# A change to a kernel

A Trainium2 kernel in raw Bass. Each change is traced through the code before it is run; then its result is given, and at the end why.

## The inputs

From the reference program:

~~~python
D_MODEL = 1024
BATCH = 1
SEQ = 256
DEPTH = 2
D_MIX = D_MODEL
HG_HEADS = 4
HG_DK = 128
HG_DV = 128
HG_W = HG_HEADS * HG_DV
HG_CHUNK = 64
NSA_HEADS = 8
NSA_KV_HEADS = 2
NSA_DH = 64
NSA_G = NSA_HEADS // NSA_KV_HEADS
NSA_W = NSA_HEADS * NSA_DH
KV_W = NSA_KV_HEADS * NSA_DH
CMP_BLOCK = 32
CMP_STRIDE = 16
CMP_HIDDEN = 128
SLC_BLOCK = 64
SLC_TOPK = 16
SLC_Q_BLOCK = 64
WINDOW = 512
Q_BLOCK = 128
FORCE_SCORE = 1e4
ROPE_THETA = 500000.0
ROPE_DIM = NSA_DH // 4
PLE_DIM = 256
RMS_EPS = 1e-6
IN_SPLITS = (HG_W,) * 5 + (NSA_W,) + (KV_W,) * 6 + (3 * NSA_HEADS, NSA_W)
IN_COLS = 5 * HG_W + NSA_W + 6 * KV_W + 3 * NSA_HEADS + NSA_W
N_EVEN = (DEPTH + 1) // 2
N_ODD = DEPTH // 2
LRU_WIDTH = D_MODEL // 2
LRU_HEADS = 8
LRU_HEAD_DIM = LRU_WIDTH // LRU_HEADS
LRU_CONV = 4
LRU_C = 8.0
LRU_MIN_RAD = 0.9
LRU_MAX_RAD = 0.999
SC_WIDTH = D_MODEL // 2
SC_CONV = 3
EVEN_IN = 2 * LRU_WIDTH + 3 * SC_WIDTH
SGU_WIDTH = D_MODEL // 2
SGU_HEADS = 8
CHUNK = 128
FOX_HEADS = 8
def setup_inputs(seed=0):
    out = dict(first_inputs(seed))
    for name, value in second_inputs(seed + 1).items():
        if name != "x":
            out[name + "_2"] = value
    return out
def setup_inputs(seed=0):
    import zlib
    import numpy as np
    out = dict(_drawn_inputs(seed))
    spreads = {}
    factors = {'hgrn_onorm_g': 4.602,
     'nsa_qnorm_g': 8.0,
     'nsa_knorm_g': 8.0,
     'cmp_pe': 4.902,
     'ple_norm_g': 5.378,
     'lru_ba_2': 8.0,
     'lru_bx_2': 5.257,
     'sgu_norm_2': 5.59,
     'fox_bf_2': 4.945,
     'sgu_b_2': 2.892}
    for name, (base, spread) in spreads.items():
        noise = np.random.default_rng([zlib.crc32(name.encode()), seed]).standard_normal(out[name].shape)
        drawn = base * np.exp(spread * noise) if base else spread * noise
        out[name] = __import__('jax').numpy.asarray(drawn.astype(out[name].dtype))
    for name, factor in factors.items():
        out[name] = (out[name] * factor).astype(out[name].dtype)
    return out
~~~

## The kernel

This version passes the check below. Parts that the changes do not touch are left out, as marked.

~~~python
from contextlib import ExitStack
import numpy as np
import concourse.bass as bass
from concourse import mybir
P = 128
T = 256
NT = T // P
D = 1024
ND = D // P
DEPTH = 2
HALF = 512
NH4 = HALF // P
# ... lines 13 to 21 left out
SLOTS = 3
PANEL = 2048
# ... lines 24 to 61 left out
    at = 0
# ... lines 63 to 117 left out
    def put(key, src, c0, n, split=True):
# ... lines 119 to 134 left out
LOADS, LOAD_NO, SPLIT_NO = panel_plan()
LANDED = []
# ... lines 137 to 140 left out
def build(nc, a, out):
    fills = {}
    bank_fills = [0] * 8
    with ExitStack() as ctx:
        def sb(name, cols, dt=F32):
            return ctx.enter_context(nc.sbuf_tensor(name, [P, cols], dt))
        sems = {}
        def sem(name):
            if name not in sems:
                sems[name] = ctx.enter_context(nc.semaphore(name))
            return sems[name]
        PS = ctx.enter_context(nc.psum_tensor("ps", [P, 4096], F32))
        ps = [PS[:, 512 * b:512 * (b + 1)] for b in range(8)]
        psum_full = [sem(f"psum_full{b}") for b in range(8)]
        psum_free = [sem(f"psum_free{b}") for b in range(8)]
        panel_landed = [sem(f"panel_landed{s}") for s in range(SLOTS)]
# ... lines 157 to 161 left out
        def v3(t, n, off=0):
            w = t.shape[1] - off
            return t[:, off:off + w].rearrange("p (n w) -> p n w", n=n)
        H = sb("residual", ND * T)
        XH, XL = sb("input_high", ND * T, F32R), sb("input_low", ND * T, F32R)
        SQ = sb("squares", ND * T)
        RAW = sb("panels", SLOTS * PANEL)
        HI, LO = sb("panels_high", SLOTS * PANEL, F32R), sb("panels_low", SLOTS * PANEL, F32R)
        Y = UW = XF = SQ
# ... lines 171 to 184 left out
        AD = sb("decay_diag", 1024)
# ... lines 186 to 203 left out
        SC = sb("cmp_scores", 256)
        SS = sb("small", 256)
        PCT = sb("cmp_probs_t", 256)
        VCB = sb("cmp_values", 512)
        HID = sb("cmp_hidden", 64)
        HIDV = sb("cmp_hidden_rep", P)
        KC = sb("cmp_k", 64)
        KCZ = sb("cmp_k_padded", 64)
# ... lines 212 to 217 stand in the diff
        raw, high_slots, low_slots = ([t[:, s * PANEL:(s + 1) * PANEL] for s in range(SLOTS)] for t in (RAW, HI, LO))
        def const(name):
            at, n = CONST_COLS[name]
            return CN[:, at:at + n]
        def vec(name, n=0, m=1):
            at = VEC_AT[name] + n
            return VC[:, at:at + m]
        h3, xf3, sq3, xh3, xl3 = (v3(t, ND) for t in (H, XF, SQ, XH, XL))
        ident = const("ident")
# ... lines 227 to 229 left out
        ad = AD[:, :].rearrange("p (h n t) -> p h n t", h=4, n=NT)
        ac = v3(AC, 4)
        vh = v3(VH, NT)
# ... lines 233 to 239 left out
        at = 0
# ... lines 241 to 248 left out
        vrows = v3(QN, 8)
        FINAL, OUT, TS = UK[:, :], KZ, SS[:, 0:8]
        def panel_size(n):
            name, l, *r = LOADS[n][0]
            return {"vv0": NKH * VV, "vv1": NKH * VV, "ff": ND * 8}.get(name, PANEL)
# ... lines 254 to 256 left out
        def free(name):
            return psum_free[fills[name][0]]
# ... lines 259 to 261 left out
        def bank(name):
            return ps[fills[name][0]]
# ... lines 264 to 286 left out
        sq_ready, sq_folded = sem("squares_ready"), sem("squares_folded")
# ... lines 288 to 305 left out
        kc_ready = sem("cmp_k_ready")
        cmp_shift_ready, cmp_exp_ready, cp_ready = (sem("cmp_shifted_ready"), sem("cmp_exp_ready"),
                                                    sem("cmp_probs_ready"))
        nmax_ready = sem("neg_max_ready")
        exps_ready = sem("exps_ready")
        p_ready = sem("probs_ready")
        sig_ready, gate_tanh_ready = sem("gate_sigmoids_ready"), sem("gate_tanh_ready")
# ... lines 313 to 318 stand in the diff
        down_done, half_done = sem("ffn_down_done"), sem("half_by_token_done")
        out_stored = sem("out_stored")
        gain_landed, token_out = sem("final_gain_landed"), sem("out_by_token_ready")
        token_squares, token_squares_added = sem("out_squares_ready"), sem("out_squares_added")
        token_rinv = sem("out_rinv_ready")
        dve_step, act_step = sem("vector_step"), sem("scalar_step")
        BF = sb("forget_bias", 1)
        glu = [v3(t, 4) for t in (SG, HZ)]
        ones, head_ones = const("ones"), const("head_ones")
# ... lines 328 to 331 left out
        unscaled_no = {n: i for i, n in enumerate(gains)}
# ... lines 333 to 336 left out
        ul, uh = ([U[:, (s * ND + c) * T:(s * ND + c + 1) * T] for c in range(ND)] for s in range(2))
        first_up = v3(KQ, 4)
        GH, GL = sb("ffn_hidden_high", 1024, F32R), sb("ffn_hidden_low", 1024, F32R)
        hidden = [v3(VH[:, par * 512:(par + 1) * 512], 2) for par in range(2)]
        gh3, gl3 = ([v3(t[:, par * 512:(par + 1) * 512], 2) for par in range(2)] for t in (GH, GL))
        block = ctx.enter_context(nc.Block())
        @block.tensor
        def _(pe):
# ... lines 345 to 352 left out
            def done(name, ins):
                order_of[name] = len(order_of)
                ins.then_inc(psum_full[fills[name][0]], 1)
                last_done[0] = name
            next_split = [SLOTS]
# ... lines 358 to 360 left out
            def freed(key, when, place):
                panel_free[key] = when
                while next_split[0] < len(SPLIT_KEYS):
                    q = next_split[0]
                    n = LOAD_NO[SPLIT_KEYS[q]]
# ... lines 366 to 372 left out
            def landed(key):
                n = LOAD_NO[key]
                pe.wait_ge(panel_landed[n % SLOTS], LANDED[n])
            def split(key):
                pe.wait_ge(low_ready, SPLIT_NO[key] + 1)
            def raw_panel(key, nk=ND, n=512):
                return raw[LOAD_NO[key] % SLOTS][:, 0:nk * n].rearrange("p (k n) -> p k n", k=nk)
# ... lines 380 to 395 left out
            def small_chunk(dst, w3, col, x3, nk=ND, m=P):
                for k in range(nk):
                    ins = pe.matmul(dst, w3[:, k, col:col + m], x3[:, k, :], start=(k == 0), stop=(k == nk - 1))
                return ins
# ... lines 400 to 414 left out
            def first_two(names, b, keys, nidx, sum_bank=0, sum_at=None):
                x = [(uh[k], ul[k]) if nidx in gains else (xh3[:, k, :], xl3[:, k, :]) for k in range(ND)]
                for i in range(2):
# ... lines 418 to 420 left out
                    for k in range(ND):
# ... lines 422 to 427 left out
                        for j in range(2):
                            ins = product3(ps[b[i]][:, j * T:(j + 1) * T],
                                           [t[:, k, j * P:(j + 1) * P] for t in parts(keys[i])],
                                           x[k], k == 0 and j == 0, True, skip_group_check=True)
                    if names:
                        done(names[i], ins)
# ... lines 434 to 436 left out
            def tokens(names, b, keys, cols=HALF, between=None):
                for n in range(NT):
                    begin(names[n], b + n)
                for h, key in enumerate(keys):
                    split(key)
                    for n in range(NT):
                        ins = by_token(ps[b + n][:, 0:cols], parts(key, NKH, cols), n, h)
                        if h == 1:
                            done(names[n], ins)
# ... lines 446 to 453 left out
            def norm_sum(nidx, b=0, quarters=range(4)):
                for g in quarters:
                    if g == 0:
                        begin(f"ms{nidx}", b)
                    pe.wait_ge(sq_ready, 4 * nidx + g + 1)
                    for c in (2 * g, 2 * g + 1):
                        ins = pe.matmul(ps[b][:, 0:T], ones, sq3[:, c, :], start=(c == 0), stop=(c == ND - 1))
                    if g == 3:
                        done(f"ms{nidx}", ins)
# ... lines 463 to 471 stand in the diff
            pe.wait_ge(const_landed, 16)
            pe.wait_ge(x_landed, 32)
            for g in range(4):
                begin(f"x{g}", g)
                for j in range(4):
                    c, n = 2 * g + j // 2, j % 2
                    ins = pe.transpose(ps[g][:, j * P:(j + 1) * P], xt[:, n, c * P:(c + 1) * P], ident)
                done(f"x{g}", ins)
            def scores(tag, u, q, keys, forget=None):
# ... lines 481 to 483 left out
                for n in range(NT):
                    w, c = (n + 1) * P, n * P
                    for r in range(2):
                        h = slice(64 * r, 64 * r + 64)
                        pe.matmul(ps[b[r]][:, c:c + w], q[h, n * P:(n + 1) * P], keys[h, r, 0:w],
                                  start=(n == 0), stop=True, tile_position=(64 * r, 0), skip_group_check=True)
                for r in range(2):
                    diagonal = ps[b[r]][:, 0:512].rearrange("p (n s) -> p n s", n=2)[:, :, 0:P]
                    ins = pe.matmul(diagonal, IDB[:, :], NGB[:, :].unsqueeze(1).to_broadcast([P, 2, P]),
                                    start=False, stop=True, skip_group_check=True)
                    if forget is None:
                        done(f"{tag}S{r}_{u}", ins)
                if forget is not None:
# ... lines 497 to 503 stand in the diff
                bb = pidx % 2
                pe.wait_ge(p_ready, pidx + 1)
                begin(f"{tag}A{u}", 6)
                for r in range(2):
                    pe.transpose(ps[6][:, r * T:r * T + P], probs[bb][0][:, r, :], ident)
                    ins = pe.transpose(ps[6][:, r * T + P:(r + 1) * T], probs[bb][1][:, r, 0:P], ident)
                done(f"{tag}A{u}", ins)
                begin(f"{tag}B{u}", 7)
                for r in range(2):
                    ins = pe.transpose(ps[7][:, r * P:(r + 1) * P], probs[bb][1][:, r, P:T], ident)
                done(f"{tag}B{u}", ins)
            def values(tag, u, pidx, vals, o, start, close=None):
# ... lines 516 to 518 left out
                for r in range(2):
                    pe.matmul(o[64 * r:64 * r + 64, :], vals(0, r), pt_lo[bb][:, r, :],
                              start=start, stop=True, skip_group_check=True)
                    ins = pe.matmul(o[64 * r:64 * r + 64, P:T], vals(1, r), pt_hi[bb][:, r, :],
                                    start=False, stop=True, skip_group_check=True)
                if close:
                    done(close, ins)
            def output(tag, l):
                for g in range(4):
# ... lines 528 to 530 left out
                    for ks in (range(0, 4), range(4, ND)):
                        for j in range(2):
                            for k in ks:
                                if g == 0:
                                    pe.wait_ge(y_ready, 4 * l + k // 2 + 1)
                                ins = product3(ps[b][:, j * T:(j + 1) * T],
                                               [t[:, k, j * P:(j + 1) * P] for t in parts(key)],
                                               tuple(t[:, k * T:(k + 1) * T] for t in ((GH, GL) if k < 4 else (XH, XL))),
                                               k == 0 and j == 0, True, skip_group_check=True)
                    done(f"{tag}{g}", ins)
# ... lines 541 to 545 left out
            for g in range((NVT + 3) // 4):
                begin(f"vec{g}", 4 + g)
                for j in range(min(4, NVT - 4 * g)):
                    r = min(P, NVEC - (4 * g + j) * P)
                    ins = pe.transpose(ps[4 + g][:, j * P:j * P + r], vrows[0:r, 4 * g + j, :], ident[0:r, 0:r])
# ... lines 551 to 554 left out
            for l in range(DEPTH):
# ... lines 556 to 775 left out
                def output_rows(g, ks):
# ... lines 777 to 780 left out
                    for j in range(2):
                        for k in ks:
                            pe.wait_ge(y_ready, 4 * l + k // 2 + 1)
                            ins = product3(ps[b][:, j * T:(j + 1) * T], [t[:, k, j * P:(j + 1) * P] for t in parts(key)],
                                           (xh3[:, k, :], xl3[:, k, :]), k == 0 and j == 0, True,
                                           skip_group_check=True)
# ... lines 787 to 820 left out
                for g in range(4):
# ... lines 822 to 825 left out
                    for j in range(2):
                        ins = small_chunk(ps[b][:, j * T:(j + 1) * T], raw_panel(("pp", l), 2, 1024),
                                          (2 * g + j) * P, ptr[:, l], nk=2)
                    done(f"pp{g}_{l}", ins)
# ... lines 830 to 835 left out
            for l in range(DEPTH):
                L = DEPTH + l
                todo = noting(L)
                if l == 0:
                    def panels(*names):
                        for name, b in names:
                            for g in range(2):
                                two_chunks(f"{name}{g}", b + g, (f"{name}{g}", L),
                                           normed=nidx if (name, g) == ("ga", 0) else None)
                    first_two(["xa0", "xa1"], (1, 2), [("xa0", L), ("xa1", L)], nidx, 0, (0, 7))
                    panels(("ga", 5))
                    pe.wait_ge(bd_landed, 64)
                    for name, w, b in (("lr", 0, (7, 0)), ("li", 512, (1, 2))):
                        for g in range(2):
# ... lines 850 to 855 left out
                            done(f"{name}{g}", ins)
                    panels(("cp", 3), ("vb", 5), ("bp", 1))
                    normed_last[nidx] = "bp1"
                else:
                    first_two(["fq0", "fq1"], (1, 2), [("fq0", L), ("fq1", L)], nidx, 0, (1, 2))
                    for g in range(2):
# ... lines 862 to 868 stand in the diff
                    pe.wait_ge(sgu_landed, 16)
                    for g in range(2):
                        begin(f"wt{g}", (7, 2)[g])
                        for j in range(4):
                            hd = 4 * g + j
                            ins = pe.transpose(ps[(7, 2)[g]][:, j * P:(j + 1) * P],
                                               PT[:, hd * P:(hd + 1) * P], ident)
                        done(f"wt{g}", ins)
                    todo(("wt",))
                    for g in range(2):
# ... lines 879 to 890 stand in the diff
                        begin(f"sg{g}", b)
                        for j in range(2):
                            for n in range(NT):
                                for r in range(2):
                                    hd = 4 * g + 2 * j + r
                                    s = j * T + n * P
                                    ins = pe.matmul(ps[b][64 * r:64 * r + 64, s:s + P],
                                                    QN[:, n * 512 + hd * 64:n * 512 + (hd + 1) * 64],
                                                    AD[:, hd * P:(hd + 1) * P], start=True, stop=True)
                        done(f"sg{g}", ins)
# ... lines 901 to 913 left out
                    def output_rows(g, ks):
                        key, b = (f"wo{g}", L), out_banks[g]
# ... lines 916 to 918 left out
                        for j in range(2):
                            for k in ks:
                                pe.wait_ge(y_ready, 4 * L + k // 2 + 1)
                                ins = product3(ps[b][:, j * T:(j + 1) * T], [t[:, k, j * P:(j + 1) * P] for t in parts(key)],
                                               (xh3[:, k, :], xl3[:, k, :]), k == 0 and j == 0, True,
                                               skip_group_check=True)
                        if ks[-1] == ND - 1:
                            done(f"wm_{l}_{g}", ins)
# ... lines 927 to 978 left out
                def down_by_token(par, w, close):
                    for n in range(NT):
                        t = slice(n * P, (n + 1) * P)
                        for h in range(2):
                            for k in range(2):
                                ins = product3(ps[4 + 2 * n + h][:, :], (gh3[par][:, k, t], gl3[par][:, k, t]),
                                               [part[:, k, h * 512:(h + 1) * 512] for part in w], False, True,
                                               skip_group_check=True)
# ... lines 987 to 990 left out
                def down(par, i, close=False, first=False):
# ... lines 992 to 1002 left out
                    for g in range(4):
                        if first:
                            begin(f"down{g}_{l}", 4 + g)
                        for j in range(2):
                            c = slice((2 * g + j) * P, (2 * g + j + 1) * P)
                            for k in range(2):
                                ins = product3(ps[4 + g][:, j * T:(j + 1) * T], [w[i][:, k, c] for i in range(2)],
                                               (gh3[par][:, k, :], gl3[par][:, k, :]),
                                               first and j == 0 and k == 0, True,
                                               skip_group_check=True)
# ... lines 1013 to 1046 left out
        def _(act):
            steps = [0]
            def link(ins):
                steps[0] += 1
                ins.then_inc(act_step, 1)
                act.wait_ge(act_step, steps[0])
            def f(dst, src, func, **kw):
                return nc.scalar.activation(dst, src, func, **kw)
            def copy_out(name, dst, src):
                full(act, name)
                nc.scalar.copy(dst, src).then_inc(free(name), 1)
            def high_part(n, slot, size=PANEL, when=None, landed=None):
                if landed is None:
                    landed = LANDED[n]
                act.wait_ge(panel_landed[n % SLOTS], landed)
                if when is not None:
                    act.wait_ge(*when)
                nc.scalar.copy(high_slots[slot][:, 0:size], raw[n % SLOTS][:, 0:size]).then_inc(high_ready, 1)
# ... lines 1065 to 1078 left out
            def input_high(nidx):
                for c in range(ND):
                    act.wait_ge(xf_ready, 8 * nidx + c + 1)
                    nc.scalar.copy(xh3[:, c, :], xf3[:, c, :]).then_inc(xh_ready, 1)
# ... lines 1083 to 1095 left out
            def square(g):
                f(sq3[:, 2 * g:2 * g + 2, :], h3[:, 2 * g:2 * g + 2, :], ACT.Square).then_inc(sq_ready, 1)
            def squares(nidx, ready, between=None, quarters=range(4)):
                if 3 in quarters and (nidx == 0 or nidx not in gains):
                    log_exp()
                for g in quarters:
# ... lines 1102 to 1104 left out
                    f(sq3[:, 2 * g:2 * g + 2, :], h3[:, 2 * g:2 * g + 2, :], ACT.Square).then_inc(sq_ready, 1)
# ... lines 1106 to 1109 left out
            def norm(nidx):
                full(act, f"ms{nidx}")
                f(RINV[:, :], bank(f"ms{nidx}")[:, 0:T], ACT.Ln, bias=EPSC[:, 0:1],
                  scale=1.0 / D).then_inc(free(f"ms{nidx}"), 1)
                drained(act, f"ms{nidx}")
# ... lines 1115 to 1117 left out
            def head_rinv(names, dst, width, n):
                for j, name in enumerate(names):
                    full(act, name)
                    w = n // len(names)
                    f(dst[:, j * w:(j + 1) * w], bank(name)[:, 0:w], ACT.Ln, bias=EPSC[:, 0:1],
                      scale=1.0 / width).then_inc(free(name), 1)
                drained(act, names[-1])
                return f(dst, dst, ACT.Exp, scale=-0.5)
            def exps(tag, u, pidx):
# ... lines 1127 to 1130 left out
                for r in range(2):
# ... lines 1132 to 1136 left out
                    ins.then_inc(free(name), 1)
# ... lines 1138 to 1161 left out
            for l in range(DEPTH):
# ... lines 1163 to 1194 left out
                for place, step, *arg in agenda[l]:
# ... lines 1196 to 1205 left out
                    elif step == "copy":
                        name, dst = f"{arg[0]}_{l}", dest[arg[0]]
                        copy_out(name, dst, bank(name)[:, 0:dst.shape[1]])
                        if arg[0] == "nq1":
                            drained(act, name)
                            f(SQ[:, 0:1024], QN[:, :], ACT.Square).then_inc(qsq_ready, 1)
                    elif step == "blocks":
# ... lines 1213 to 1219 left out
                        ins.then_inc(free(name), 1)
# ... lines 1221 to 1225 left out
                    elif step == "gates":
                        for n in range(NT):
# ... lines 1228 to 1230 left out
                            f(gates[:, n, :], bank(name)[:, 2 * P:VV], ACT.Exp, scale=-1.0).then_inc(free(name), 1)
# ... lines 1232 to 1240 left out
                    elif step == "k_pad":
# ... lines 1242 to 1248 left out
                        ins.then_inc(free(name), 1)
# ... lines 1250 to 1262 left out
                    elif step == "o_square":
# ... lines 1264 to 1266 left out
                        f(SQ[:, 0:1024], QP[:, :], ACT.Square).then_inc(osq_ready, 1)
# ... lines 1268 to 1272 left out
                    elif step == "cmp_softmax":
                        act.wait_ge(cmp_shift_ready, l + 1)
                        f(SC[:, :], SC[:, :], ACT.Exp).then_inc(cmp_exp_ready, 1)
# ... lines 1276 to 1305 left out
                for g in range(4):
# ... lines 1307 to 1309 left out
                    f(Y[:, s], bank(name)[:, :], ACT.Sigmoid).then_inc(free(name), 1)
# ... lines 1311 to 1315 left out
            for l in range(DEPTH):
                if l == 0:
# ... lines 1318 to 1332 left out
                    for g in range(2):
                        full(act, f"ga{g}")
                        f(SG[:, g * 512:(g + 1) * 512], bank(f"ga{g}")[:, :],
                          ACT.Gelu_apprx_tanh).then_inc(free(f"ga{g}"), 1)
                        split_after(f"ga{g}")
                    for name, dst, bias in (("lr", HZ, "lru_ba_2"), ("li", NZ, "lru_bx_2")):
                        for g in range(2):
# ... lines 1340 to 1344 left out
                            ins.then_inc(free(f"{name}{g}"), 1)
# ... lines 1346 to 1374 left out
                else:
# ... lines 1376 to 1387 left out
                    for g in range(2):
# ... lines 1389 to 1391 left out
                        nc.scalar.copy(kz[64:128, g, 1, :, :], src[64:128]).then_inc(free(f"fk{g}"), 1)
# ... lines 1393 to 1397 left out
                    for place, step, *arg in agenda[DEPTH + l]:
# ... lines 1399 to 1402 left out
                        elif step == "zg":
                            for n in range(NT):
                                full(act, f"zg{n}")
                                f(QN[:, n * 512:(n + 1) * 512], bank(f"zg{n}")[:, :],
                                  ACT.Gelu_apprx_tanh).then_inc(free(f"zg{n}"), 1)
# ... lines 1408 to 1421 left out
                        elif step == "zu":
                            g = arg[0]
                            full(act, f"zu{g}")
                            f(SG[:, g * 512:(g + 1) * 512], bank(f"zu{g}")[:, :],
                              ACT.Gelu_apprx_tanh).then_inc(free(f"zu{g}"), 1)
# ... lines 1427 to 1514 left out
        def _(dve):
            steps = [0]
            V = nc.vector
            def step(ins):
                steps[0] += 1
                ins.then_inc(dve_step, 1)
            def settle():
                dve.wait_ge(dve_step, steps[0])
            def link(ins):
                step(ins)
                settle()
            def wide(col, shape):
                return col.to_broadcast(shape)
            def normed(nidx, gain, g0):
# ... lines 1529 to 1531 left out
                def chunk_low(c):
                    dve.wait_ge(xh_ready, 8 * nidx + c + 1)
                    V.tensor_tensor(xl3[:, c, :], xf3[:, c, :], xh3[:, c, :].bitcast(F32),
                                    ALU.subtract).then_inc(xn_ready, 1)
# ... lines 1536 to 1542 left out
            def unscaled_low(nidx, g):
                for c in (2 * g, 2 * g + 1):
                    dve.wait_ge(uh_ready, 8 * unscaled_no[nidx] + c + 1)
                    V.scalar_tensor_tensor(ul[c], h3[:, c, :], vec(gains[nidx][0], gains[nidx][1] + c),
                                           uh[c].bitcast(F32), ALU.mult, ALU.subtract).then_inc(u_ready, 1)
# ... lines 1548 to 1553 left out
            def scale_out(name, dst, factor=None):
                full(dve, name)
                scaled(dst, bank(name)[:, :], factor).then_inc(free(name), 1)
            def mixed_low(m, i):
                s = slice(i * 512, (i + 1) * 512)
                dve.wait_ge(yh_ready, 4 * m + i + 1)
                high, low = (GH, GL) if m == DEPTH and i < 2 else (XH, XL)
                V.tensor_tensor(low[:, s], Y[:, s], high[:, s].bitcast(F32), ALU.subtract).then_inc(y_ready, 1)
            def low_part(n, slot, count, size=PANEL):
                dve.wait_ge(high_ready, count)
                V.tensor_tensor(low_slots[slot][:, 0:size], raw[n % SLOTS][:, 0:size], high_slots[slot][:, 0:size].bitcast(F32),
                                ALU.subtract).then_inc(low_ready, 1)
            next_low = [0]
            def split_low(place, most=len(SPLIT_KEYS)):
                while next_low[0] < most and next_low[0] in high_from and high_from[next_low[0]] <= place:
                    q = next_low[0]
                    n = LOAD_NO[SPLIT_KEYS[q]]
                    low_part(n, q % SLOTS, q + 1, panel_size(n))
# ... lines 1572 to 1584 left out
            def normalise(tag, u, pidx, gate=None):
# ... lines 1586 to 1592 left out
                                         s4.rearrange("p (n r) -> p n r", n=NT), gate, ALU.mult))
                for n in range(NT):
                    w = (n + 1) * P
                    ins = V.tensor_tensor(probs[bb][n], probs[bb][n],
                                          s4[:, 2 * n:2 * n + 2].unsqueeze(2).to_broadcast([P, 2, w]), ALU.mult)
                ins.then_inc(p_ready, 1)
            def fold(nidx, g):
# ... lines 1600 to 1609 stand in the diff
                V.tensor_tensor(H[:, s], H[:, s], bank(name)[:, :], ALU.add).then_inc(free(name), 1)
            def add_odd_output(nidx):
                add_quarter("wm_1_0", 0)
                split_after("wm_1_0")
                unscaled_low(nidx, 0)
                add_quarter("wm_1_1", 1)
                add_quarter("wm_1_2", 2)
# ... lines 1617 to 1651 left out
            for t in (AD, AB, KZ, KCZ):
                V.memset(t[:, :], 0.0)
            step(V.memset(ZR[:, :], 0.0))
# ... lines 1655 to 1657 left out
            for g in range(4):
                full(dve, f"x{g}")
                V.tensor_copy(H[:, g * 512:(g + 1) * 512], bank(f"x{g}")[:, :]).then_inc(free(f"x{g}"), 1)
# ... lines 1661 to 1701 left out
            for l in range(DEPTH):
# ... lines 1703 to 1718 left out
                def level(n, g):
# ... lines 1720 to 1731 left out
                    elif n == NBLK_LVL:
# ... lines 1733 to 1736 left out
                        ins.then_inc(free(name), 1)
# ... lines 1738 to 1763 left out
                for place, kind, *arg in agenda[l]:
# ... lines 1765 to 1809 left out
                    elif kind == "hidden":
# ... lines 1811 to 1813 left out
                        V.tensor_tensor(HID[:, :], bank(f"hid_{l}")[:, 0:64], SS[:, 0:64],
                                        ALU.mult).then_inc(free(f"hid_{l}"), 1)
                        drained(dve, f"hid_{l}")
                        V.tensor_copy(HIDV[:, :].rearrange("p (g r c) -> p g r c", g=2, r=4),
                                      HID[:, 32:64].rearrange("p (g c) -> p g c", g=2).unsqueeze(2)
                                      .to_broadcast([P, 2, 4, 16])).then_inc(hidden_ready, 1)
                    elif kind == "cmp_kv":
                        full(dve, f"vc_{l}")
                        V.tensor_tensor(v3(VCB, 8), const("head16").unsqueeze(2).to_broadcast([P, 8, 64]),
                                        bank(f"vc_{l}")[:, 0:64].unsqueeze(1).to_broadcast([P, 8, 64]),
                                        ALU.mult).then_inc(free(f"vc_{l}"), 1)
# ... lines 1825 to 1837 left out
                    elif kind == "cmp_softmax":
# ... lines 1839 to 1846 left out
                        V.tensor_tensor(s4, by_tile("cmp_neg"),
                                        bank(name)[:, 0:256].rearrange("p (n h c) -> p n h c", n=NT, h=8),
                                        ALU.add).then_inc(free(name), 1)
                        drained(dve, name)
                        link(V.tensor_reduce(r2, s3, AX_X, ALU.max))
                        V.tensor_tensor(s3, s3, r2.unsqueeze(2).to_broadcast([P, 16, 16]),
                                        ALU.subtract).then_inc(cmp_shift_ready, 1)
# ... lines 1854 to 1868 left out
                    elif kind == "on_half":
                        name = f"on0_{l}"
                        full(dve, name)
                        V.scalar_tensor_tensor(Y[:, 1024:1536], bank(name)[:, :], 0.5, NZ[:, 0:512],
                                               ALU.mult, ALU.mult).then_inc(free(name), 1)
# ... lines 1874 to 1890 left out
                    elif kind == "on":
                        name = f"on1_{l}"
                        full(dve, name)
                        V.scalar_tensor_tensor(Y[:, 1536:2048], bank(name)[:, :], 0.5, NZ[:, 512:1024],
                                               ALU.mult, ALU.mult).then_inc(free(name), 1)
# ... lines 1896 to 1910 left out
                for g in range(4):
# ... lines 1912 to 1915 left out
                    V.tensor_tensor(H[:, s], H[:, s], Y[:, s], ALU.add).then_inc(h_ready, 1)
# ... lines 1917 to 1925 left out
            for l in range(DEPTH):
                if l == 0:
# ... lines 1928 to 1956 left out
                    V.scalar_tensor_tensor(QR[:, :], UW[:, 0:1024], 1.0, QR[:, :], ALU.add,
# ... lines 1958 to 1960 left out
                    for c in range(4):
                        s = slice(c * T, (c + 1) * T)
                        step(V.tensor_tensor_scan(UW[:, 1024 + c * T:1024 + (c + 1) * T], QN[:, s], QR[:, s], 0.0,
                                                  ALU.mult, ALU.add))
# ... lines 1965 to 1967 left out
                    settle()
                    for g in range(2):
                        s = slice(g * 512, (g + 1) * 512)
                        V.tensor_tensor(Y[:, s], UW[:, 1024 + g * 512:1024 + (g + 1) * 512], SG[:, s],
# ... lines 1972 to 1975 left out
                    for g in range(2):
                        drained(dve, f"cp{g}")
                        full(dve, f"vb{g}")
                        V.tensor_tensor(QP[:, g * 512:(g + 1) * 512], bank(f"vb{g}")[:, :],
                                        KQ[:, g * 512:(g + 1) * 512], ALU.mult).then_inc(free(f"vb{g}"), 1)
# ... lines 1981 to 1984 left out
                    for g in range(2):
                        dve.wait_ge(conv_ready, 3 + g)
                        step(taps(None, g, lambda j: QP[:, (2 * g + j) * T:(2 * g + j + 1) * T], AD,
                                  "sconv_w_2", 3))
                    settle()
                    for g in range(2):
                        full(dve, f"bp{g}")
                        V.tensor_tensor(Y[:, 1024 + g * 512:1024 + (g + 1) * 512], bank(f"bp{g}")[:, :],
                                        AD[:, g * 512:(g + 1) * 512], ALU.mult).then_inc(free(f"bp{g}"), 1)
# ... lines 1994 to 1996 left out
                        mixed_low(DEPTH, i)
                    split_after("bp1")
                else:
                    split_after("down3_0")
                    normed(nidx, "mix1_norm_2", 0)
                    for name in ("fq0", "fq1", "fk0", "fk1"):
# ... lines 2003 to 2012 stand in the diff
                    link(V.tensor_scalar(SC[0:8, :], SC[0:8, :], 0.0, None, ALU.min))
                    dve.wait_ge(act_part, 5)
# ... lines 2015 to 2024 stand in the diff
                            row_max("f", arg[0], 8 * DEPTH + arg[0])
                        elif kind == "normalise":
                            normalise("f", arg[0], 8 * DEPTH + arg[0])
                        elif kind == "zg":
                            dve.wait_ge(act_part, 6)
                            V.tensor_reduce(NT16[:, :], NZ[:, :].rearrange("p (q d) -> p q d", d=64), AX_X,
                                            ALU.add).then_inc(dve_part, 1)
                        elif kind == "zg_norm":
                            dve.wait_ge(act_part, 7)
                            V.tensor_tensor(QN[:, :].rearrange("p (q d) -> p q d", d=64),
                                            QN[:, :].rearrange("p (q d) -> p q d", d=64),
                                            NT16[:, :].unsqueeze(2).to_broadcast([P, 16, 64]),
                                            ALU.mult).then_inc(sgu_ready, 1)
                        elif kind == "wt":
                            for g in range(2):
                                full(dve, f"wt{g}")
                                V.tensor_tensor(AD[:, g * 512:(g + 1) * 512].rearrange("p (j t) -> p j t", j=4),
                                                v3(bank(f"wt{g}"), 4),
                                                const("upper").unsqueeze(1).to_broadcast([P, 4, P]),
                                                ALU.mult).then_inc(free(f"wt{g}"), 1)
                        elif kind in ("sg0", "sg1"):
# ... lines 2046 to 2049 left out
                            for j in range(2):
                                c = 2 * g + j
                                ins = V.scalar_tensor_tensor(
                                    v3(HZ, 4)[:, c, :].rearrange("p (n t) -> p n t", n=NT),
                                    bank(kind)[:, j * T:(j + 1) * T].rearrange("p (n t) -> p n t", n=NT),
                                    vec("sgu_norm_2", c), v3(AC, 4)[:, c:c + 1, :].to_broadcast([P, NT, P]),
                                    ALU.mult, ALU.add)
                            ins.then_inc(free(kind), 1)
# ... lines 2058 to 2066 left out
                        elif kind == "fo":
                            g = arg[0]
                            full(dve, f"fo{g}")
                            V.tensor_copy(Y[:, 1024 + g * 512:1024 + (g + 1) * 512],
                                          bank(f"fo{g}")[:, :]).then_inc(free(f"fo{g}"), 1)
# ... lines 2072 to 2086 left out
                def rounds(par, i, first=False, last=False):
# ... lines 2088 to 2138 left out
                    V.tensor_tensor(gl3[par], hidden[par], gh3[par].bitcast(F32), ALU.subtract).then_inc(act_ready, 1)
# ... lines 2140 to 2149 left out
            for n in range(NT):
                b = fills[f"res{n}0"][0]
                dve.wait_ge(token_squares, n + 1)
                V.tensor_tensor(TS[:, 4 + n:5 + n], TS[:, 2 * n:2 * n + 1], TS[:, 2 * n + 1:2 * n + 2],
                                ALU.add).then_inc(token_squares_added, 1)
# ... lines 2155 to 2165 left out
        def _(sp):
# ... lines 2167 to 2173 left out
            def load_panel(n):
# ... lines 2175 to 2191 left out
                for c, m in parts:
                    sp.dma_start(dst[:, :, at:at + m],
                                 w[:, c:c + m].rearrange("(k p) n -> p k n", p=P)).then_inc(panel_landed[n % SLOTS], 16)
# ... lines 2195 to 2206 left out
            sp.dma_start(BF[0:8, 0:1], a["fox_bf_2"].rearrange("a h -> h a")).then_inc(bias_landed, 16)
            def ffn(l):
                n0, q0 = LOAD_NO[("gate", l, 0)], SPLIT_NO[("gate", l, 0)]
                def round_loads(par, i):
                    for kind in range(3):
# ... lines 2212 to 2220 left out
                        sp.dma_start(dst, src).then_inc(panel_landed[n % SLOTS], 16)
# ... lines 2222 to 2227 left out
            for n, (key, *_) in enumerate(LOADS):
# ... lines 2229 to 2244 left out
                if name == "fk0":
                    sp.dma_start(FINAL, a["final_norm_2"].unsqueeze(0).to_broadcast([P, D])).then_inc(gain_landed, 16)
                    sp.dma_start(PT[:, 0:1024].rearrange("p (h s) -> p h s", h=8),
                                 a["sgu_w_2"][0].rearrange("h t s -> t h s")).then_inc(sgu_landed, 16)
                    for h in range(8):
                        r, c = h % 2, h // 2
                        sp.dma_start(AC[64 * r:64 * r + 64, c * P:(c + 1) * P],
                                     a["sgu_b_2"][0, h:h + 1, :].to_broadcast([64, P])).then_inc(bt_landed, 16)
# ... lines 2253 to 2275 left out
~~~

## The check

Each version is built for the chip and then run in the instruction-level simulator with its race detector on. The run must end, and the outputs must be finite and agree with the reference within bounds. A version can fail by a data race, a semaphore race, a deadlock, NaN or inf, wrong values, a read of memory that it has not written, or a refusal by the build. The simulator fills memory that was never written with NaN and refuses most reads of bytes that still belong to an earlier tile. The race detector takes semaphore waits and drains, with what follows from them, as order. Queue order serves between TensorE's matmuls and transposes, except in the row-tile case below; on another engine it does not order a compute instruction's write after an earlier compute instruction's read, whatever the distance. It also counts as data races, when nothing orders them, two engines on one PSUM bank and 32-partition quadrant, reads included; two matmuls from different row tiles of one tiling mode into one bank and quadrant; and two Pool instructions in which different Q7 cores both read or both write the same 16 partitions, the cores being counted from each operand's start partition. A wait on an engine's compute instruction covers its earlier compute instructions. Most reads of SBUF or PSUM bytes last written under another tensor's name are refused, padding included.

## Change 1, to the kernel above

~~~diff
--- before.py
+++ after.py
@@ -212,6 +212,10 @@
         NM = sb("neg_max", 8)
         SM = sb("prob_sums", 8)
         PP = FK
+        FP = VCB[:, 0:T]
+        FWT = sb("forget_weights", ND * 40, F32R)
+        FW = FWT[:, :].rearrange("p (k n) -> p k n", k=ND)
+        ONR = sb("ones_rounded", P, F32R)
         HP = NZ[:, 0:256]
         ZR = sb("zeros", P)
         NT16 = sb("head_stats", 16)
@@ -313,6 +317,7 @@
         conv_ready = sem("conv_first_tap_ready")
         act_part = sem("scalar_part_ready")
         dve_part = sem("vector_part_ready")
+        forget_weights_ready = sem("forget_weights_ready")
         forget_ready, sgu_ready, y_ready = sem("forget_ready"), sem("sgu_ready"), sem("mixed_ready")
         taps_ready, first_back_done = sem("ffn_first_taps_ready"), sem("ffn_second_taps_done")
         silu_ready, act_ready = sem("ffn_silu_ready"), sem("ffn_hidden_ready")
@@ -463,9 +468,7 @@
             def folded_sum(nidx, b=0):
                 begin(f"ms{nidx}", b)
                 pe.wait_ge(sq_folded, nidx)
-                for c in range(2):
-                    ins = pe.matmul(ps[b][:, 0:T], ones, sq3[:, c, :], start=(c == 0), stop=(c == 1))
-                done(f"ms{nidx}", ins)
+                done(f"ms{nidx}", pe.matmul(ps[b][:, 0:T], ones, sq3[:, 0, :], start=True, stop=True))
             def product(name, b, n, lhs, rhs):
                 begin(name, b)
                 done(name, pe.matmul(ps[b][:, 0:n], lhs, rhs, start=True, stop=True))
@@ -497,7 +500,7 @@
                     for r in range(2):
                         for n in range(NT):
                             w, c = (n + 1) * P, n * P
-                            ins = pe.matmul(ps[b[r]][:, c:c + w], ones[0:8, :], forget[:, r, 0:w],
+                            ins = pe.matmul(ps[b[r]][:, c:c + w], ONR[:, :], forget[:, r, 0:w],
                                             start=False, stop=True, skip_group_check=True)
                         done(f"{tag}S{r}_{u}", ins)
             def turn(tag, u, pidx):
@@ -862,7 +865,13 @@
                         two_chunks(f"fk{g}", 3 + g, (f"fk{g}", L), normed=nidx if g == 0 else None)
                     landed(("ff", L))
                     begin("fl", 7)
-                    done("fl", small_chunk(ps[7][0:8, 0:T], raw_panel(("ff", L), ND, 8), 0, xf3, m=8))
+                    pe.wait_ge(forget_weights_ready, 1)
+                    for k in range(ND):
+                        pe.matmul(ps[7][0:40, 0:T], FW[:, k, :], xh3[:, k, :], start=(k == 0), stop=True,
+                                  skip_group_check=True)
+                        ins = pe.matmul(ps[7][0:40, T:2 * T], FW[:, k, :], xl3[:, k, :], start=False, stop=True,
+                                        skip_group_check=True)
+                    done("fl", ins)
                     release(("ff", L))
                     tokens(["zg0", "zg1"], 0, [("zg0", L), ("zg1", L)])
                     todo(("zg",))
@@ -879,12 +888,12 @@
                         two_chunks(f"zu{g}", 5 + g, (f"zu{g}", L))
                         todo(("zu", g))
                     todo(("zg_norm",))
-                    pe.wait_ge(forget_ready, 1)
+                    pe.wait_ge(forget_ready, 2)
                     drained(pe, "fq1")
                     drained(pe, "fk1")
                     def unit(u):
                         scores("f", u, QR[:, u * T:(u + 1) * T], kz[:, u // 2, :, u % 2, :],
-                               UW[0:8, :].rearrange("p (h t) -> p h t", h=8)[:, 2 * u:2 * u + 2, :])
+                               v3((GH, GL)[u // 2], 4)[:, 2 * (u % 2):2 * (u % 2) + 2, :])
                         todo(("scores", u))
                     def mix_tokens(g):
                         b = 6 + g
@@ -1600,10 +1609,10 @@
                 dve.wait_ge(sq_ready, 4 * nidx + g + 1)
                 settle()
                 ins = V.tensor_tensor(SQ[:, 0:512], SQ[:, 0:512], SQ[:, g * 512:(g + 1) * 512], ALU.add)
+                step(ins)
                 if g == 3:
-                    ins.then_inc(sq_folded, 1)
-                else:
-                    step(ins)
+                    settle()
+                    V.tensor_tensor(SQ[:, 0:T], SQ[:, 0:T], SQ[:, T:2 * T], ALU.add).then_inc(sq_folded, 1)
             def add_quarter(name, g):
                 full(dve, name)
                 s = slice(g * 512, (g + 1) * 512)
@@ -2003,10 +2012,22 @@
                         if name[:2] == "fq":
                             scale_out(name, QR[:, int(name[2]) * 512:(int(name[2]) + 1) * 512], 0.125)
                         split_after(name)
+                        if name == "fq1":
+                            n = LOAD_NO[("ff", DEPTH + l)]
+                            src = raw[n % SLOTS][:, 0:ND * 8].rearrange("p (k n) -> p k n", k=ND)
+                            step(V.tensor_copy(FW, ZR[:, 0:40].unsqueeze(1).to_broadcast([P, ND, 40])))
+                            dve.wait_ge(panel_landed[n % SLOTS], LANDED[n])
+                            settle()
+                            link(V.tensor_copy(FW[:, :, 0:8], src))
+                            V.tensor_tensor(FW[:, :, 32:40], src, FW[:, :, 0:8].bitcast(F32),
+                                            ALU.subtract).then_inc(forget_weights_ready, 1)
+                    step(V.memset(FP, 0.0))
+                    step(V.tensor_copy(ONR[:, :], ones))
                     dve.wait_ge(bias_landed, 16)
                     full(dve, "fl")
-                    V.tensor_scalar(SC[0:8, :], bank("fl")[0:8, 0:T], BF[0:8, 0:1], None,
-                                    ALU.add).then_inc(free("fl"), 1)
+                    link(V.tensor_scalar(SC[0:8, :], bank("fl")[0:8, 0:T], BF[0:8, 0:1], None, ALU.add))
+                    link(V.tensor_tensor(SC[0:8, :], SC[0:8, :], bank("fl")[0:8, T:2 * T], ALU.add))
+                    V.tensor_tensor(SC[0:8, :], SC[0:8, :], bank("fl")[32:40, 0:T], ALU.add).then_inc(free("fl"), 1)
                     drained(dve, "fl")
                     V.scalar_tensor_tensor(SS[0:8, :], SC[0:8, :], -1.0, SC[0:8, :], ALU.mult,
                                            ALU.min).then_inc(dve_part, 1)
@@ -2015,10 +2036,12 @@
                     link(V.tensor_tensor(SC[0:8, :], SS[0:8, :], SC[0:8, :], ALU.subtract))
                     link(V.tensor_tensor_scan(PCT[0:8, :], ones[0:8, 0:1].to_broadcast([8, T]), SC[0:8, :], 0.0,
                                               ALU.mult, ALU.add))
-                    V.tensor_tensor(UW[0:8, :].rearrange("p (h t) -> p h t", h=8),
-                                    PCT[0:8, :].unsqueeze(1).to_broadcast([8, 8, T]),
-                                    ident[0:8, 0:8].unsqueeze(2).to_broadcast([8, 8, T]),
-                                    ALU.mult).then_inc(forget_ready, 1)
+                    link(V.tensor_copy(FP[0:8, :].bitcast(F32R), PCT[0:8, :]))
+                    link(V.tensor_tensor(FP[32:40, :], PCT[0:8, :], FP[0:8, :], ALU.subtract))
+                    for i, t in enumerate((GH, GL)):
+                        V.tensor_tensor(v3(t, 4), FP.unsqueeze(1).to_broadcast([P, 4, T]),
+                                        const("sum_of_four")[:, 4 * i:4 * i + 4].unsqueeze(2).to_broadcast([P, 4, T]),
+                                        ALU.mult).then_inc(forget_ready, 1)
                     split_after("fl")
                     for place, kind, *arg in agenda[DEPTH + l]:
                         if kind == "scores":
~~~

### Trace

1. Hunks in order.
 - New tensors: `FP = VCB[:, 0:T]`, `FWT` (320 F32R columns) and `ONR` (128 F32R columns).
 - New semaphore `forget_weights_ready`.
 - `folded_sum`: two matmuls over `sq3` become one.
 - `scores`: the forget term uses `ONR[:, :]` (K=128) instead of `ones[0:8, :]`.
 - `fl`: 16 F32R matmuls into bank 7, rows 0:40, columns 0:512.
 - `forget_ready` is awaited at 2, and the forget operand is now GH/GL.
 - `fold` adds a halving step.
 - DVE: `FW` is built after `fq1`; `FP` and `ONR` are filled; three adds collect `fl`.
 - DVE: a split of PCT into high and low, then two multiplies into GH and GL.

2. Fold. Does one 256-column matmul still cover every chunk? After g=3, SQ[:,0:512] holds the even chunks in 0:256 and the odd ones in 256:512. `step(ins)` then `settle()` orders that write before `SQ[:, 0:T] + SQ[:, T:2*T]`, and only this last add increments `sq_folded`, once per norm as before. PE waits `sq_folded >= nidx` and multiplies `ones` by `sq3[:, 0, :]`. The sum is the same and the in-place add is elementwise. Closed.

3. Building `FW`.
 - The zero fill of [P, 8, 40] reads ZR, which is filled at the start, and is stepped.
 - `settle()` precedes the copy into columns 0:8. That copy is linked, so the subtract reading `FW[:, :, 0:8].bitcast(F32)` sees it.
 - Columns 32:40 receive src minus high, rounded to F32R. Columns 8:32 stay zero, so every byte PE loads is written.
 - The raw panel has an explicit `panel_landed` wait. Its slot is reused after `release(("ff", L))`, and PE has by then waited `forget_weights_ready`, so the DVE read is ordered before the next load.

4. Can the new DVE wait deadlock? DVE stops after `fq1` for the ff panel, before `split_after("fk0")`. PE consumes fq0, fq1, fk0, fk1, ff; if LOADS follows that order with SLOTS = 3, ff takes the raw slot of fq1. The raw fq1 data is finished once its low part is made, and `full` on fq1 implies that split. fk1 likewise reuses fq0's slot. `split_after(name)` runs before the block. PE needs `forget_weights_ready` only after fk1. The plan and the SP waits are left out; no printed line closes a cycle.

5. `fl` in bank 7.
 - k=0: the first matmul has start=True on rows 0:40, columns 0:256. The Trainium skill's PSUM page says this clears the written-bits of the whole 2 KiB bank over the quadrants written, here partitions 0-63.
 - The second matmul, start=False on columns 256:512, finds clear bits and overwrites.
 - k=1, 4 and 7: both halves add. The bits set over the rest of quadrant 1 harm nothing, since rows 40:64 are not read and the next group there begins afresh.
 - The width is 512 fp32, exactly one bank. `done` is on the last matmul and covers the earlier ones.
 - Rows 0:8 hold Wh·xh and, in the right half, Wh·xl; rows 32:40 on the left hold Wl·xh. `xh3` and `xl3` are read by the preceding `two_chunks(... normed=nidx)`.

6. DVE collecting `fl`. Add one: bank rows 0:8 plus BF, linked. Add two: SC plus columns 256:512, linked. Add three: SC plus rows 32:40, incrementing `free("fl")`. Each has one PSUM tensor input. The quadrant hazard concerns two SBUF inputs; the third add has one SBUF input at partition 0 and a PSUM input at 32. `drained(dve, "fl")` then protects the read of SC. The bank is freed only by the third add, after the first two are complete.

7. `FP`. VCB's earlier readers are the compressed-attention matmuls of the earlier layers, finished long before `full` on fq0 is satisfied for this layer. The memset is stepped, and later `link`s settle the total, so it precedes `FP[0:8, :].bitcast(F32R)`. The rounded copy is linked. The subtract has both inputs at partition 0 and its output at 32, and is linked too. All 128 rows are thus written: high in 0:8, low in 32:40, zero elsewhere.

8. Does `sum_of_four` select the right rows? Its definition is left out. The compressed probabilities are laid out `(n h c)` with h=8 and c=16, so transposed the partition is h*16+c. A sum over the four heads of a KV group would have ones in column c at rows c, 16+c, 32+c and 48+c. For columns 0 to 7, those rows of FP are high, low, zero and zero. The choice of base 32 for the low part agrees with this. Column h of the product therefore keeps exactly head h's high and low rows. This rests on the inferred constant.

9. Head indexing. GH gets columns 0:4 and GL columns 4:8. Unit 0 reads GH heads 0 and 1; unit 1 GH 2 and 3; unit 2 GL 0 and 1, that is heads 4 and 5; unit 3 GL 2 and 3, heads 6 and 7. The old slice 2u:2u+2 agrees. With `ONR` all ones, each output row gets high + low, as the old K=8 fp32 product gave. n=0 writes columns 0:128; n=1 writes 128:384.

10. Ordering on GH/GL. Earlier uses are the even layer's mixing and feed-forward. Their DVE reads feed PE through `act_ready`, and DVE later consumes the down products, so PE reads and its own reads precede the new writes. PE waits `forget_ready` 2, one per write. Queue order alone on DVE is not needed, since both increments must arrive. `ONR`'s copy was stepped and settled earlier. In this layer `mixed_low` uses XH/XL because m is not DEPTH, and the later feed-forward writes follow PE's score work.

11. Rounding and rules. Each F32R matmul operand (`FW`, `ONR`, GH, GL, XH, XL) is written by an instruction with F32R output. Dropping Wl·xl is negligible beside fp32 error, and high plus low keeps the cumulative forget term. The row-tiled score matmuls are already followed by a full-array one in the same bank. Growth is 1280 + 512 = 1792 bytes per partition; the total cannot be formed.

12. Weighing. No printed line yields a fault. The riskiest accesses are GH/GL built through `const("sum_of_four")`, closed by zero-filled `FP` and the 0/32 placement, and the early ff wait, closed by the slot count. The expectation is a pass, with residual doubt on the hidden constant and load plan.

Verdict before the run: it passes the check (chance of passing: 83 in 100).

### Result

The version passed the check. It also gave the right result on a Trainium2 chip.

## Why change 1 passed

A near version failed with a data race:

~~~text
PsumBankConflict: PSUM bank conflict (core 0): PE WRITE(ps) and the earlier PE WRITE(ps) both use PSUM bank 3, partitions 0-31, and nothing orders them: the earlier instruction is PE instruction #5851 and engine PE is only synchronized with PE instructions through #5751. PSUM collision: two Tensor Engine matmuls from different row tiles (stationary operands at SBUF partitions 64 and 0, tiling mode 64x128) write the same PSUM bank quadrant (partitions 0-127 and 0-127) without ordering. The PE array runs different row tiles of one tiling mode concurrently; on trn2 this is NRT error 1004 (PSUM_COLLISION) at 4 or more fp32 columns per matmul and silently wrong sums at 1-2 columns.
[cut]
~~~

From that version to this one (the hunks that bear on the fault; one other is left out):

~~~diff
--- before.py
+++ after.py
@@ -501,5 +501,5 @@
                         for n in range(NT):
                             w, c = (n + 1) * P, n * P
-                            ins = pe.matmul(ps[b[r]][:, c:c + w], ONR[0:40, :], forget[:, r, 0:w],
+                            ins = pe.matmul(ps[b[r]][:, c:c + w], ONR[:, :], forget[:, r, 0:w],
                                             start=False, stop=True, skip_group_check=True)
                         done(f"{tag}S{r}_{u}", ins)
@@ -894,5 +894,5 @@
                     def unit(u):
                         scores("f", u, QR[:, u * T:(u + 1) * T], kz[:, u // 2, :, u % 2, :],
-                               v3((GH, GL)[u // 2], 4)[0:40, 2 * (u % 2):2 * (u % 2) + 2, :])
+                               v3((GH, GL)[u // 2], 4)[:, 2 * (u % 2):2 * (u % 2) + 2, :])
                         todo(("scores", u))
                     def mix_tokens(g):
@@ -2022,6 +2022,6 @@
                             V.tensor_tensor(FW[:, :, 32:40], src, FW[:, :, 0:8].bitcast(F32),
                                             ALU.subtract).then_inc(forget_weights_ready, 1)
-                    step(V.memset(FP[0:40, :], 0.0))
-                    step(V.tensor_copy(ONR[0:40, :], ones[0:40, :]))
+                    step(V.memset(FP, 0.0))
+                    step(V.tensor_copy(ONR[:, :], ones))
                     dve.wait_ge(bias_landed, 16)
                     full(dve, "fl")
@@ -2040,6 +2040,6 @@
                     link(V.tensor_tensor(FP[32:40, :], PCT[0:8, :], FP[0:8, :], ALU.subtract))
                     for i, t in enumerate((GH, GL)):
-                        V.tensor_tensor(v3(t, 4)[0:40], FP[0:40, :].unsqueeze(1).to_broadcast([40, 4, T]),
-                                        const("sum_of_four")[0:40, 4 * i:4 * i + 4].unsqueeze(2).to_broadcast([40, 4, T]),
+                        V.tensor_tensor(v3(t, 4), FP.unsqueeze(1).to_broadcast([P, 4, T]),
+                                        const("sum_of_four")[:, 4 * i:4 * i + 4].unsqueeze(2).to_broadcast([P, 4, T]),
                                         ALU.mult).then_inc(forget_ready, 1)
                     split_after("fl")
~~~

The riskiest place is the forget term in `scores`. Each bank first takes score products from `q[h, ...]` at partitions 0 or 64 with 64 rows, two row tiles of one mode. The forget product then writes the same bank, and the message says that queue order does not serve between different row tiles of one tiling mode.

`ONR[:, :]` with `v3((GH, GL)[u // 2], 4)[:, ...]` contracts over all 128 partitions, so this product is not a row tile of the 64x128 mode. The near version's `ONR[0:40, :]` has 40 rows at partition 0. The message shows such a product in mode 64x128, as tile 0, against stationary data at 64 in bank 3. The likely pair is the r=1 score product and the r=1 forget product; the message does not name them. If so, the full-array `IDB` product between them did not order them for the checker.

The earlier kernel's `ones[0:8, :]` stood at partition 0 too; 8 rows fit a 32-row tile, so it likely fell in another tiling mode.

The full width is sound because `V.memset(FP, 0.0)`, the 128-row copy into `ONR` and the 128-row writes of GH and GL fill every row with finite values, zero where FP has no part. The rule is the message's; the Trainium skill's PSUM page also gives error 1004 for different row tiles of one mode.

The trace in hindsight. The forecast was right. Step 11 comes nearest to the deciding point, but it rests on a full-array product having followed the row-tiled ones before. It never says that the forget product is itself full height, nor that 40 rows would make it a 64-row tile. Step 7 supplies the other half: all 128 rows of `FP` are written. Step 8 guessed the contents of `sum_of_four`, and step 4 guessed the panel order; the check and the chip result settle that the values are right and that nothing hangs.

To carry over. When a change alters the contraction rows of a matmul that accumulates into a bank also written by row-tiled matmuls, work out its row tile from its start partition and the row part of its tiling mode (the 64 of 64x128) from its height. If it is padded to full height, check that every padded row is written.
